# A change to a kernel

A Trainium2 kernel in raw Bass. Each change is traced through the code before it is run; then its result is given, and at the end why.

## The inputs

From the reference program:

~~~python
D_MODEL = 1024
BATCH = 1
SEQ = 256
DEPTH = 2
GRID_W = 64
CTX_LEN = 256
N_GROUPS = 4
GROUP_W = D_MODEL // N_GROUPS
HEADS = 4
HEAD_DIM = GROUP_W // HEADS
CHUNK = 128
DIFF_QK = HEAD_DIM // 2
ROT_HALF = DIFF_QK // 2
ROPE_THETA = 10000.0
Q_BLOCK = 128
D_FF = 2816
EPS = 1e-6
G_AU, G_AV, G_BX, G_BB, G_BC, G_CF, G_DQ, G_DK, G_DV = range(9)
IN_COLS = 9 * GROUP_W
KV_COL0 = G_DK * GROUP_W
DEPTH_2 = 1
MLSTM_HEADS = 4
MLSTM_DH = 128
MLSTM_W = MLSTM_HEADS * MLSTM_DH
MLSTM_GATES = 2 * 2 * MLSTM_HEADS
MLSTM_CHUNK = 128
ATTN_Q_HEADS = 8
ATTN_KV_HEADS = 2
ATTN_GROUP = ATTN_Q_HEADS // ATTN_KV_HEADS
ATTN_DH = 64
ATTN_Q_W = ATTN_Q_HEADS * ATTN_DH
ATTN_KV_W = ATTN_KV_HEADS * ATTN_DH
WINDOW = 128
ATTN_BLOCK = 128
ROPE_BASE = 10000.0
ROPE_AXIS_FREQS = ATTN_DH // 4
N_BRANCH = 2
IN_SIZES = (MLSTM_W, MLSTM_W, MLSTM_W, MLSTM_W, MLSTM_GATES,
            ATTN_Q_W, ATTN_KV_W, ATTN_KV_W, N_BRANCH * D_MODEL)
PEER_HEADS = 8
PEER_N_KEYS = 128
PEER_KEY_DIM = 256
def setup_inputs(seed=0):
    out = dict(first_inputs(seed))
    for name, value in second_inputs(seed + 1).items():
        if name != "x":
            out[name + "_2"] = value
    return out
def setup_inputs(seed=0):
    import zlib
    import numpy as np
    out = dict(_drawn_inputs(seed))
    spreads = {}
    factors = {'norm2_g': 2.895,
     'gmlp_bs': 5.136,
     'lambda_q1': 3.424,
     'lambda_q2': 4.065,
     'lambda_k2': 3.422,
     'subln_g': 4.718,
     'norm_mix_g_2': 2.935,
     'mlstm_norm_g_2': 17.555,
     'attn_q_norm_g_2': 8.0,
     'attn_k_norm_g_2': 8.0,
     'attn_sink_2': 8.0,
     'norm_ffn_g_2': 11.848}
    for name, (base, spread) in spreads.items():
        noise = np.random.default_rng([zlib.crc32(name.encode()), seed]).standard_normal(out[name].shape)
        drawn = base * np.exp(spread * noise) if base else spread * noise
        out[name] = __import__('jax').numpy.asarray(drawn.astype(out[name].dtype))
    for name, factor in factors.items():
        out[name] = (out[name] * factor).astype(out[name].dtype)
    return out
~~~

## The kernel

This version passes the check below. Parts that the changes do not touch are left out, as marked.

~~~python
import math
from contextlib import ExitStack
import numpy as np
import concourse.bass as bass
from concourse import mybir
F32 = mybir.dt.float32
F32R = mybir.dt.float32r
U32 = mybir.dt.uint32
ALU = mybir.AluOpType
ACT = mybir.ActivationFunctionType
AX_X = mybir.AxisListType.X
DEPTH = 2
EPS = 1e-6
NRAW = 4
# ... lines 15 to 24 left out
    def mark(self, *key):
        self.n += 1
        if key:
            self.values[key] = self.n
        return self.sem, 1
# ... lines 30 to 32 left out
    def then_inc(self, sem, n):
        return self
# ... lines 35 to 39 left out
    def wait_ge(self, signal, *key):
        if self.e is None:
            return
        n = signal.values[key]
        if self.passed.get(signal.name, 0) < n:
            self.passed[signal.name] = n
            self.e.wait_ge(signal.sem, n)
    def wait_sem(self, name, sem, n):
        if self.e is None:
            return
        if self.passed.get(name, 0) < n:
            self.passed[name] = n
            self.e.wait_ge(sem, n)
class Tensor(Engine):
    def mm(self, out, lhs, rhs, first, last, skip=False):
# ... lines 55 to 64 stand in the diff
        self.mm(out, ll, rh, False, False, skip)
        return self.mm(out, lh, rh, False, last, skip)
    def turn(self, out, src, eye):
        if self.e is None:
            return DRY
        return self.e.transpose(out, src, eye)
class Vector(Engine):
    def tt(self, out, a, b, op):
        return DRY if self.e is None else self.e.tensor_tensor(out, a, b, op)
    def ts(self, out, a, s0, s1, op0, op1=None):
        if self.e is None:
# ... lines 76 to 83 left out
    def copy(self, out, a):
        return DRY if self.e is None else self.e.tensor_copy(out, a)
# ... lines 86 to 89 left out
    def memset(self, out, v):
        return DRY if self.e is None else self.e.memset(out, v)
# ... lines 92 to 102 left out
    def copy(self, out, a, **kw):
        return DRY if self.e is None else self.e.activation(out, a, ACT.Copy, **kw)
class Ring:
    def __init__(self, at, names, until):
        self.at, self.n, self.names, self.until = list(at), 0, names, until
    def take(self, key, *release):
        i = self.at[self.n % len(self.at)]
        self.n += 1
        self.names[key] = i
        before = self.until.get(i)
        self.until[i] = release
        return i, before
def _fields(spec):
    at, out = 0, {}
    for name, n in spec:
        out[name] = (at, n)
# ... lines 119 to 125 stand in the diff
CST, NCST = _fields([("perm1", 128), ("cos1", 256), ("sin1", 256), ("dftn", 1024), ("cd", 128), ("sd", 128),
                     ("ws", 1024), ("bs", 512)])
CS2, NCS2 = _fields([("perm2", 128), ("cos2", 256), ("sin2", 256), ("cf", 512), ("cb", 512), ("win", 256),
                     ("sel", 512)])
class Box:
    pass
def weight_tiles(ins):
# ... lines 133 to 145 stand in the diff
            for what in fills_at(l, u):
                if what[0] == "four":
# ... lines 148 to 155 stand in the diff
            for m in range(8 * third, min(8 * third + 8, 22)):
                add(("wup", l, m), ins[f"wup{l}"][m])
                add(("wup", l, 22 + m), ins[f"wup{l}"][22 + m])
                if m == 0:
                    ada(l, 40, 48)
            n = 128 * min(8, 22 - 8 * third)
            for m in range(8):
                add(("wdn", l, third, m), ins[f"wdn{l}"][8 * third + m, :, 0:n], n)
                if third < 2:
                    ada(l + 1, 8 * third + m, 8 * third + m + 1)
    w2 = ins["win2"]
    ada(2, 16, 17)
    for i in (16, 17):
        add(("w2", i), w2[i], pool=2)
# ... lines 170 to 180 stand in the diff
        add(("wbr", m), ins["wbr2"][m])
    for m in range(8):
        add(("wout", 2, m), ins["wout2"][m])
    ada(2, 40, 41)
    for m in range(2):
        add(("wq", m), ins["wq2"][m])
    ada(2, 41, 48)
    for m in range(2, 16):
        add(("wq", m), ins["wq2"][m])
    for m in range(2):
        add(("keys", m), ins["keys2"][m], TILE, False)
    for m in range(128):
        add(("up", m), ins["ut2"][m], pool=1 if m >= 2 else False)
    for m in range(128):
        add(("down", m), ins["v2"][m])
# ... lines 196 to 213 left out
def ada_at(l, u):
    n = n_units(l)
    return 17 + 20 * u // n, 17 + 20 * (u + 1) // n
# ... lines 217 to 222 left out
def build(nc, ins, out):
    with ExitStack() as ctx:
        emit(nc, ctx, ins, out)
def emit(nc, ctx, ins, out):
    def sb(name, n, dt=F32, at=ctx):
        return at.enter_context(nc.sbuf_tensor(name, [128, n], dt))
    RAW = sb("RAW", NRAW * TILE)
    TH = sb("TH", NSPLIT * TILE, F32R)
    TL = sb("TL", NSPLIT * TILE, F32R)
    HXh = sb("HXh", 2048, F32R)
    HXl = sb("HXl", 2048, F32R)
    XX = sb("XX", 2048)
    PT = sb("P", NPAR)
# ... lines 236 to 242 stand in the diff
    HTl = sb("Hl", 4096, F32R, at=early)
    CT = sb("C", NCST, at=early)
    X = XT[:, :].rearrange("p (k t) -> p k t", k=8)
# ... lines 246 to 252 stand in the diff
    RT = [SQ[2][:, 0:256], SQ[2][:, 256:512]]
    layers = []
    for l in range(DEPTH):
        y, phase, temps = Box(), ExitStack(), ExitStack()
        y.MIX = sb(f"l{l}MIX", 4096, at=phase)[:, :].rearrange("p (k t) -> p k t", k=8)
        y.prob = [sb(f"l{l}prob{i}", 1024, at=temps) for i in range(2)]
        y.att = [sb(f"l{l}att{i}", 512, at=temps) for i in range(2)]
        y.attT = [sb(f"l{l}attT{i}", 512, at=temps) for i in range(2)]
        y.q, y.k, y.u, y.cv, y.o = (sb(f"l{l}{n}", 1024, at=temps)[:, :].rearrange("p (j t) -> p j t", j=2)
                                    for n in ("q", "k", "u", "cv", "o"))
        y.vd, y.va = (sb(f"l{l}{n}", 1024, at=temps)[:, :].rearrange("p (b c) -> p b c", b=4) for n in ("vd", "va"))
# ... lines 264 to 269 left out
        first = [t[:, :].rearrange("p (k t) -> p k t", k=4) for t in (HXh, HXl)]
        y.MIXh, y.MIXl = ([z[k // 4][:, k % 4, :] for k in range(8)] for z in zip(first, second))
# ... lines 272 to 304 left out
    early.close()
# ... lines 306 to 316 left out
    e.S = [upper(2048) for _ in range(2)]
# ... lines 318 to 329 left out
    PS = [ctx.enter_context(nc.psum_tensor(f"ps{i}", [128, 512], F32)) for i in range(8)]
    ADA_BANK = PS[7]
# ... lines 332 to 335 left out
    s_ring = [sem(f"ring_in{i}") for i in range(NRAW)]
    sems = {n: sem(n) for n in ("pe_done", "dve_done", "act_done", "pool_done")}
    values = {n: {} for n in sems}
    def par(name, a=0, b=None):
        at, n = PAR[name]
        return PT[:, at + a:at + (n if b is None else b)]
    def cst(name, a=0, b=None):
        at, n = (CST if name in CST else CS2)[name]
        return CT[:, at + a:at + (n if b is None else b)]
    eye, ones, iota = par("eye"), par("ones"), par("iota")
    order = weight_tiles(ins)
    at_tile = {t[0]: i for i, t in enumerate(order)}
    assert len(at_tile) == len(order)
    slot_of, user_of, before = {}, [None] * NSPLIT, {}
# ... lines 350 to 354 left out
    def raw(i):
        return RAW[:, (i % NRAW) * TILE:(i % NRAW) * TILE + order[i][2]]
# ... lines 357 to 360 left out
    def weights(i, n=128):
        return [v.rearrange("p (k m) -> p k m", m=n) for v in (high(i), low(i))]
    def adac(l, part, k, s):
# ... lines 364 to 368 left out
    def tensor_program(pe, s):
        P, D, A, G = s
        bank_until.clear()
        ring = [Ring(range(7), bank_of, bank_until)]
        squares = [0]
        def bank(key, *release):
            i, freed = ring[0].take(key, *release)
            if freed:
                pe.wait_ge(*freed)
            return PS[i]
        def fence(k):
# ... lines 380 to 409 stand in the diff
                pe.wait_ge(A, "square", squares[0])
                pe.mm(o[:, 0:t], lhs, SQ[square_in(tag, i)][:, 0:t], i == 0, i == n - 1)\
                    .then_inc(*P.mark("squared", squares[0]))
                squares[0] += 1
        def project(key, rhs, t, ready, *release):
            i = at_tile[key]
            split_done(i)
            o = bank(("z",) + key, *release)
            wh, wl = weights(i)
            for k in range(8):
                pe.wait_ge(*ready(k))
                last = pe.mm3(o[:, 0:t], (wh[:, k, :], wl[:, k, :]), rhs(k), k == 0, k == 7)
            last.then_inc(*P.mark("used", i))
        def project_two(keys, rhs, t, ready, *releases):
            two = [at_tile[key] for key in keys]
            o = []
            for i, key, release in zip(two, keys, releases):
                split_done(i)
                o.append(bank(("z",) + key, *release))
            for k in range(8):
                pe.wait_ge(*ready(k))
                for z, i in enumerate(two):
                    wh, wl = weights(i)
                    last = pe.mm3(o[z][:, 0:t], (wh[:, k, :], wl[:, k, :]), rhs(k), k == 0, k == 7)
# ... lines 434 to 437 left out
        def turn_rows(i, n, key, *release):
            pe.wait_ge(A, "tr", *key)
            o = bank(("row",) + key, *release)
            for tb in range(n):
                c = slice(128 * tb, 128 * tb + 128)
                last = pe.turn(o[:, c], TR[i][:, c], eye)
            last.then_inc(*P.mark("row", *key))
        ada(0, 0, 2)
        stats(("n1", 0), 8, 512, ones)
        ada(0, 2, 16)
        for l, y in enumerate(layers):
# ... lines 449 to 453 left out
            pe.mm(o[:, 0:2], ones[0:32, :], nlam_lp[0:32, :], True, True).then_inc(*P.mark("lam", l))
            if l:
                stats(("n1", l), 8, 512, ones)
# ... lines 457 to 466 left out
            def rope(name, j):
# ... lines 468 to 470 left out
                pe.mm(o[:, 0:256], cst("perm1"), src[:, j, 0:256], True, True).then_inc(*P.mark("rp", l, name, j))
# ... lines 472 to 483 left out
            def scores(n):
# ... lines 485 to 488 left out
                for mp in range(2):
                    o = bank(("s", l, n, mp), A, "exp", l, n, mp)
                    r = r0 + 32 * mp
                    last = pe.mm_at(o[:, 0:cols], y.q[r:r + 32, j, 256 * st + 128 * qb:256 * st + 128 * qb + 128],
                                    y.k[r:r + 32, j, k0:k0 + cols], (r, 0))
                last.then_inc(*P.mark("s", l, n))
            def fill(what):
                if what[0] == "mix_a":
# ... lines 497 to 499 left out
                    for tb in range(NTB):
                        for hh in range(2):
                            hd = 2 * j + hh
                            last = pe.mm(o[64 * hh:64 * hh + 64, 128 * tb:128 * tb + 128],
# ... lines 504 to 511 left out
                elif what[0] == "four2":
# ... lines 513 to 515 left out
                    for c in range(2):
                        last = pe.mm(o[:, :], y.fc[:, 2 * st + c, 128 * j:128 * j + 128],
# ... lines 518 to 521 left out
                    pe.mm(o[:, 0:256], cst("cd"), y.PQ[j][:, 0:256], True, False)
                    pe.mm(o[:, 0:256], cst("sd"), y.PQ[j][:, 256:512], False, True)\
# ... lines 524 to 530 left out
            for n, (st, qb, hd) in enumerate(units):
# ... lines 532 to 534 left out
                for c in range(nk):
                    last = pe.turn(o[:, 128 * c:128 * c + 128], y.att[n % 2][:, 128 * c:128 * c + 128], eye)
# ... lines 537 to 541 left out
                ada(l, *ada_at(l, n))
# ... lines 543 to 546 left out
                for c in range(nk):
                    tb = c + (0 if st == 0 else 2)
                    last = pe.mm(o[r0:r0 + 64, 0:128], y.vd[:, tb, 64 * hd:64 * hd + 64],
                                 y.attT[n % 2][:, 128 * c:128 * c + 128], c == 0, c == nk - 1)
                last.then_inc(*P.mark("o", l, n))
            for j in range(2):
                ada(l, 37 + j, 38 + j)
                stats(("o", l, j), 1, T, par("blk64"))
# ... lines 555 to 564 left out
            stats(("n2", l), 8, T, ones)
# ... lines 566 to 568 left out
            for third in range(3):
# ... lines 570 to 578 left out
                for i in range(8):
                    key = ("wdn", l, third, i)
                    w = at_tile[key]
                    split_done(w)
                    o = bank(("z",) + key, D, "res2", l, third, i)
                    wh, wl = weights(w)
                    for k, mm_ in enumerate(ms):
                        pe.wait_ge(D, "mid_low", l, mm_)
                        last = pe.mm3(o[:, 0:T], (wh[:, k, :], wl[:, k, :]),
# ... lines 588 to 592 left out
        stats(("final",), 8, 256, ones)
# ... lines 594 to 596 left out
        stats(("n1", 2), 8, 512, ones)
# ... lines 598 to 602 left out
        split_done(w)
        wh, wl = weights(w, 16)
        for g in range(4):
            o = bank(("gate_row", g), D, "gate_row", g, 1)
            for k in range(8):
                c = slice(4 * g, 4 * g + 4)
                pe.wait_ge(*h1(k))
                last = pe.mm3(o[0:4, :], (wh[:, k, c], wl[:, k, c]), (Hh[:, k, :], Hl[:, k, :]), k == 0, k == 7)
            last.then_inc(*P.mark("gate_row", g))
        P.note("used", w)
        def head_stats(c):
            stats(("head", c), 1, 512 if c == 4 else 256, par("blk64"))
        def head_rope(c):
# ... lines 616 to 618 left out
            pe.mm(o[:, 0:256], cst("perm2"), src, True, True).then_inc(*P.mark("hr", c))
# ... lines 620 to 636 left out
        def scores2(n):
# ... lines 638 to 641 left out
            pe.mm_at(o[:, :], m.qa[r:r + 64, c, 128 * qb:128 * qb + 128], m.ka[r:r + 64, :], (r, 0))\
                .then_inc(*P.mark("s2", n))
        def recur5(d):
            pe.wait_ge(D, "rec_cols", d)
            o = bank(("rec", d), D, "rec_t", d)
            for tb in range(4):
                last = pe.turn(o[:, 4 * tb:4 * tb + 4], m.spare[4 * d + 3][:, 128 * tb:128 * tb + 128], eye[0:4, 0:4])
# ... lines 649 to 664 left out
        for n, (c, kv, qb) in enumerate(a_units):
            pe.wait_ge(D, "att2", n)
            o = bank(("turn2", n), A, "attT2", n)
            for kc in range(4):
                last = pe.turn(o[:, 128 * kc:128 * kc + 128], m.prob[n % 3][:, 128 * kc:128 * kc + 128], eye)
# ... lines 670 to 681 left out
            for kc in range(4):
                last = pe.mm(o[r:r + 64, 0:128], m.vt[:, kc, 64 * kv:64 * kv + 64],
# ... lines 684 to 687 left out
        def lstm_scores(hd):
# ... lines 689 to 691 left out
            for tb in range(4):
                if tb % 2 == 0:
                    o = bank(("ls", hd, tb // 2), D, "weighed", hd, 1)
                last = pe.mm(o[:, 256 * (tb % 2):256 * (tb % 2) + 256], m.km[:, hd, 128 * tb:128 * tb + 128],
# ... lines 696 to 698 left out
        def row(hd, d):
# ... lines 700 to 702 left out
            pe.mm(o[:, :], cst("sel", 128 * hd, 128 * hd + 128)[0:4, :], m.keep[d][0:4, :], True, True)\
# ... lines 704 to 706 left out
        for hd in range(4):
            for d in range(2):
# ... lines 709 to 717 left out
                for which, c0 in (("num", 0), ("den", 256)):
                    for i, tb in enumerate((2, 3, 0, 1)):
                        lo, hi, _ = seen(d, tb)
                        lhs = m.vm[:, tb, 128 * hd:128 * hd + 128] if which == "num" else ones
                        last = pe.mm(o[:, c0 + lo:c0 + hi], lhs, m.PP[d][:, 256 * tb + lo:256 * tb + hi],
# ... lines 723 to 726 left out
        for z in range(2):
            stats(("lstm", z), 1, 512, ones)
        fence("merge")
        for mm_ in range(8):
# ... lines 731 to 734 left out
            split_done(w)
            wh, wl = weights(w)
            o = bank(("z", "wbr", mm_), D, "merged_a", mm_)
            for k in range(8):
                pe.wait_ge(D, "branch_low", k)
                last = pe.mm3(o[:, 256 * (k // 4):256 * (k // 4) + 256], (wh[:, k, :], wl[:, k, :]),
# ... lines 741 to 744 left out
                    lambda k: (D, "merge_low", k), D, "res1", 2, i)
        def hx(k):
            return e.HX[0][:, k, :], e.HX[1][:, k, :]
        def h3(k):
            return G, "h_low", "m2", 2, k
        stats(("n2", 2), 8, 256, ones)
        ada(2, 40, 41)
        project_two([("wq", 0), ("wq", 1)], hx, 256, h3, (A, "pq", 0), (A, "pq", 1))
        fence("experts")
        ada(2, 41, 48)
        for c in range(2, 16):
# ... lines 756 to 762 stand in the diff
                    o = bank(("ks", tb, q4), A, "ks", tb, q4)
                    for z in range(4):
                        c = 4 * q4 + z
                        last = pe.mm(o[:, 128 * z:128 * z + 128], e.q[:, c, 128 * tb:128 * tb + 128],
                                     raw(w)[:, 128 * (c % 8):128 * (c % 8) + 128], True, True)
                    last.then_inc(*P.mark("ks", tb, q4))
            P.note("used", w)
        u_ring, rest = Ring(range(3), bank_of, bank_until), Ring(range(3, 7), bank_of, bank_until)
        def up(lo, hi):
            ring[0] = u_ring
            for a in range(lo, hi):
                project(("up", a), hx, 256, h3, A, "gelu", a)
            ring[0] = rest
        def turn_choice(tb):
            pe.wait_ge(D, "chosen", tb)
            o = bank(("choice", tb), D, "choice", tb, 2)
            for z, v in enumerate((e.idA, e.idB, e.gsm)):
                last = pe.turn(o[:, 128 * z:128 * z + 128], v, eye)
# ... lines 781 to 788 left out
        for q in range(64):
# ... lines 790 to 794 left out
            for yy in range(4):
                c = slice(128 * yy, 128 * yy + 128)
                last = pe.mm(o[:, c], ob[:, c], oa[:, c], True, True)
# ... lines 798 to 801 left out
        for a in range(128):
            w = at_tile["down", a]
            split_done(w)
# ... lines 805 to 811 left out
        for tb in range(2):
            for half in range(2):
                o = bank(("turn_out", tb, half), A, "out", tb, half)
                pe.wait_ge(D, "added", 7)
                for z in range(4):
                    last = pe.turn(o[:, 128 * z:128 * z + 128], e.XP[:, 4 * half + z, 128 * tb:128 * tb + 128], eye)
# ... lines 818 to 826 left out
    def scalar_program(act, s):
        P, D, A, G = s
# ... lines 829 to 837 left out
        def highs(upto):
            while done[0] <= min(upto, len(order) - 1):
                i = done[0]
                done[0] += 1
                if not order[i][3]:
                    continue
                act.wait_sem(f"ring_in{i % NRAW}", s_ring[i % NRAW], 16 * (i // NRAW + 1))
                if before[i] is not None:
                    act.wait_ge(P, "used", before[i])
                act.copy(high(i), raw(i)).then_inc(*A.mark("high", i))
        def ada(b, lo, hi):
            for i in range(lo, hi):
                if i == 0:
# ... lines 851 to 866 stand in the diff
            for i, src in enumerate(srcs):
                j, n = square_in(tag, i), squares[0]
                if j in square_user:
                    act.wait_ge(P, "squared", square_user[j])
                act.act(SQ[j][:, 0:t], src, ACT.Square).then_inc(*A.mark("square", n))
                square_user[j] = n
                squares[0] += 1
            act.wait_ge(P, "squared", squares[0] - 1)
            if divided[0]:
                act.wait_ge(D, "rstd", *divided[0])
            divided[0] = tag
            act.act(STD[:, 0:t], ps("ss", *tag)[:, 0:t], ACT.Sqrt, bias=epsc, scale=1.0 / div)\
# ... lines 879 to 894 left out
        for l, y in enumerate(layers):
# ... lines 896 to 964 left out
            for n, (st, qb, hd) in enumerate(units):
# ... lines 966 to 974 left out
                ada(l, *ada_at(l, n))
# ... lines 976 to 989 left out
            for third in range(3):
                ms = range(8 * third, min(8 * third + 8, 22))
                for mm_ in ms:
# ... lines 993 to 1001 left out
                    act.copy(o, ps("z", "wup", l, mm_)[:, 0:T], scale=par(f"fconv{l}", 3 * mm_ + 1, 3 * mm_ + 2))\
# ... lines 1003 to 1048 left out
        def exps2(n):
# ... lines 1050 to 1058 left out
            act.act(es, par("sink", hd, hd + 1), ACT.Exp, bias=mx).then_inc(*A.mark("sink2", n))
# ... lines 1060 to 1106 left out
        for hd in range(4):
            for d in range(2):
                for tb in range(4):
                    n = 8 * hd + 4 * d + tb
                    lo, hi, _ = seen(d, tb)
                    dd = m.DD[n % 3]
                    act.wait_ge(D, "decay", n)
                    act.act(dd[:, lo:hi], dd[:, lo:hi], ACT.Exp).then_inc(*A.mark("decay", n))
# ... lines 1115 to 1160 left out
        def up(lo, hi):
            for a in range(lo, hi):
# ... lines 1163 to 1173 left out
        for q in range(64):
# ... lines 1175 to 1177 left out
            for yy in range(3):
                tk = 4 * q + yy
                last = act.act(oa[:, 128 * yy:128 * yy + 128], iota, ACT.Abs, scale=-1.0, bias=e.iA[:, tk:tk + 1])
                last.then_inc(*A.mark("apart", q, yy))
            act.wait_ge(A, "apart", q, 2)
            act.act(oa[:, 0:384], oa[:, 0:384], ACT.Relu, scale=-1.0, bias=ones[:, 0:1]).then_inc(*A.mark("hot_a", q))
# ... lines 1184 to 1197 left out
    def vector_program(dve, s):
        P, D, A, G = s
# ... lines 1200 to 1202 left out
            D.note("fence", k)
            for other in (P, A, G):
                dve.wait_ge(other, "fence", k)
        def used(*key):
            return "used", at_tile[key]
        def lows(upto):
            while done[0] <= min(upto, len(order) - 1):
                i = done[0]
                done[0] += 1
                if order[i][3] and not order[i][4]:
                    dve.wait_ge(A, "high", i)
# ... lines 1214 to 1224 stand in the diff
                    dve.wait_ge(P, "adac", b, g)
                    dve.tt(ADAS[b % 2][:, 8 * g:8 * g + 8].rearrange("p (m c) -> p m c", c=2),
                           ps("adac", b, g)[:, 0:8].rearrange("p (m c) -> p m c", c=2),
                           bias.rearrange("p (m o) -> p m o", o=1).to_broadcast([128, 4, 2]), ALU.add)\
                        .then_inc(*D.mark("ada", b, g))
        def scales(tag, l, name, part, slot):
            o = MOD[:, 16 * slot:16 * slot + 16].rearrange("p (m c) -> p m c", c=2)
            src = ADAS[l % 2][:, 16 * part:16 * part + 16].rearrange("p (m c) -> p m c", c=2)
            dve.wait_ge(D, "ada", l, 2 * part + 1)
            dve.ts(o, src, 1.0, None, ALU.add).then_inc(*D.mark("scale1", *tag))
            dve.wait_ge(D, "scale1", *tag)
            dve.tt(o, o, par(name).rearrange("p (m o) -> p m o", o=1).to_broadcast([128, 8, 2]), ALU.mult)\
                .then_inc(*D.mark("scale", *tag))
        def stats(tag, t):
# ... lines 1239 to 1241 left out
            dve.recip(RSTD[:, 0:t], STD[:, 0:t]).then_inc(*D.mark("rstd", *tag))
        def modulated(tag, l, slot, shift, t, streams):
# ... lines 1244 to 1247 left out
            for k in range(8):
# ... lines 1249 to 1251 left out
                dve.tt(v, X[:, k, 0:t], RSTD[:, 0:t], ALU.mult).then_inc(*D.mark("h_norm", *tag, k))
                dve.wait_ge(D, "h_norm", *tag, k)
                for st in streams:
                    vs = v[:, 256 * st:256 * st + 256]
                    dve.ts(vs, vs, MOD[:, 16 * slot + 2 * k + st:16 * slot + 2 * k + st + 1], adac(l, shift, k, st),
                           ALU.mult, ALU.add).then_inc(*D.mark("h_mod", *tag, k, st))
        def residual(key, o, l, row, gate, streams):
            for st in streams:
                x = X[:, row, 256 * st:256 * st + 256]
                last = dve.stt(x, o[:, 256 * st:256 * st + 256], adac(l, gate, row, st), x, ALU.mult, ALU.add)
                last.then_inc(*D.mark(*(key if st == streams[-1] else ())))
        def conv_taps(key, o, src, w, n):
            ov, sv = o.rearrange("p (s t) -> p s t", t=256), src.rearrange("p (s t) -> p s t", t=256)
            dve.stt(ov[:, :, 1:256], sv[:, :, 0:255], w(0), ov[:, :, 1:256], ALU.mult, ALU.add)\
                .then_inc(*D.mark(*key, "before"))
            dve.wait_ge(D, *key, "before")
# ... lines 1268 to 1273 stand in the diff
        ada(0, 2, 16)
        dve.wait_sem("x_in", s_x, 16)
        for l, y in enumerate(layers):
            lam_init = 0.8 - 0.6 * math.exp(-0.3 * l)
            strs, units = streams_of(l), units_of(l)
            T = 256 * len(strs)
            NTB = T // 128
            scales(("m1", l), l, f"n1g{l}", 1, 0)
            lm = par(f"lam{l}")
            dve.tt(nlam_lp[0:32, :], lm[0:32, 0:2], lm[0:32, 2:4], ALU.mult).then_inc(*D.mark("lp", l))
            dve.wait_ge(A, "le", l)
            dve.tt(nlam, nlam_le[:, 1:2], nlam_le[:, 0:1], ALU.subtract).then_inc(*D.mark("nlam0", l))
            dve.wait_ge(D, "nlam0", l)
            dve.ts(nlam, nlam, -lam_init, None, ALU.add).then_inc(*D.mark("nlam", l))
            dve.ts(sg, par(f"subln{l}"), 1.0 - lam_init, None, ALU.mult).then_inc(*D.mark("sg", l))
# ... lines 1289 to 1362 left out
            def fill(what):
# ... lines 1364 to 1383 left out
                elif what[0] == "gate":
# ... lines 1385 to 1391 left out
                    if g == 4:
                        bx, o = y.bx[:, j, 0:T], y.cv[:, j, 0:T]
                        def tap(i):
                            return par(f"sconv{l}", 3 * j + i, 3 * j + i + 1)
# ... lines 1396 to 1407 left out
            for n in range(len(units)):
# ... lines 1409 to 1414 left out
                ada(l, *ada_at(l, n))
# ... lines 1416 to 1418 left out
            for j in range(2):
# ... lines 1420 to 1422 left out
                dve.stt(y.MIX[:, 6 + j, 0:T], y.o[:, j, 0:T], sg, RSTD[:, 0:T], ALU.mult, ALU.mult)\
# ... lines 1424 to 1429 left out
            for k in range(8):
                dve.wait_ge(A, "mix_high", l, k)
                dve.tt(y.MIXl[k][:, 0:T], y.MIX[:, k, 0:T], y.MIXh[k][:, 0:T].bitcast(F32), ALU.subtract)\
# ... lines 1433 to 1443 left out
            for third in range(3):
                ms = range(8 * third, min(8 * third + 8, 22))
                for mm_ in ms:
# ... lines 1447 to 1451 left out
                    def tap(i):
                        return par(f"fconv{l}", 3 * mm_ + i, 3 * mm_ + i + 1)
# ... lines 1454 to 1462 left out
                    dve.tt(y.MIDl[:, mm_ % 8, 0:T], o, y.MIDh[:, mm_ % 8, 0:T].bitcast(F32), ALU.subtract)\
# ... lines 1464 to 1474 left out
        for k in range(8):
            dve.stt(X[:, k, 0:256], X[:, k, 0:256], par("finalg", k, k + 1), RSTD[:, 0:256], ALU.mult, ALU.mult)\
# ... lines 1477 to 1487 left out
        for g in range(4):
# ... lines 1489 to 1492 left out
            for half in range(2):
                src = o[:, 256:512] if half == 0 else o[:, 0:256]
                dve.ts(v[:, 256 * half:256 * half + 256], src[:, ::-1] if d else src, par("gbias", g, g + 1)[0:4, :],
                       None, ALU.add).then_inc(*D.mark("gate_row", g, half))
        def head_norm(c):
# ... lines 1498 to 1501 left out
            dve.stt(dst, dst, par("kg" if c == 4 else "qg"), RSTD[:, 0:t], ALU.mult, ALU.mult)\
# ... lines 1503 to 1528 left out
        def softmax2(n):
# ... lines 1530 to 1542 left out
            dve.stt(mx, mx, SCALE2, par("sink", hd, hd + 1), ALU.mult, ALU.max).then_inc(*D.mark("max2_sink", n))
            dve.wait_ge(D, "max2_sink", n)
            dve.ts(mx, mx, -1.0, None, ALU.mult).then_inc(*D.mark("max2", n))
        def normal2(n):
# ... lines 1547 to 1549 left out
            dve.tt(rc, sm, es, ALU.add).then_inc(*D.mark("sum2", n))
            dve.wait_ge(D, "sum2", n)
# ... lines 1552 to 1560 left out
        def recurrence(d, step):
# ... lines 1562 to 1566 left out
            elif step == 2:
# ... lines 1568 to 1570 left out
                dve.tt(gf, gf, t1, ALU.subtract).then_inc(*D.mark("rec_f", d))
# ... lines 1572 to 1574 left out
                dve.tt(gi, gi, t2, ALU.subtract).then_inc(*D.mark("rec_i", d))
# ... lines 1576 to 1620 left out
        def times(hd, d, tb):
            n = 8 * hd + 4 * d + tb
            lo, hi, cut = seen(d, tb)
            dd = m.DD[n % 3]
            o = m.PP[d][:, 256 * tb + lo:256 * tb + hi]
# ... lines 1626 to 1629 left out
            dve.stt(o, ps("ls", hd, tb // 2)[:, 256 * (tb % 2) + lo:256 * (tb % 2) + hi], SCALE3, dd[:, lo:hi],
# ... lines 1631 to 1649 left out
        last = None
        for hd in range(4):
            for d in range(2):
                for tb in range(4):
                    n = 8 * hd + 4 * d + tb
                    lo, hi, _ = seen(d, tb)
# ... lines 1656 to 1659 left out
                    dve.ts(m.DD[n % 3][:, lo:hi], m.RB[d][:, lo:hi], m.cT[:, 16 * d + 4 * tb + hd:16 * d + 4 * tb + hd + 1],
# ... lines 1661 to 1671 left out
        for z in range(2):
            stats(("lstm", z), 512)
            dve.wait_ge(D, "rstd", "lstm", z)
            for hd in (2 * z, 2 * z + 1):
                v = m.mT[:, hd, :]
                dve.stt(v, v, par("mng", hd, hd + 1), RSTD[:, 256 * (hd % 2):256 * (hd % 2) + 256], ALU.mult, ALU.mult)\
# ... lines 1678 to 1684 left out
        for k in range(8):
            dve.wait_ge(A, "branch_high", k)
            dve.tt(m.BRl[:, k, :], m.mT[:, k, :] if k < 4 else m.aT[:, k - 4, :], m.BRh[:, k, :].bitcast(F32),
                   ALU.subtract).then_inc(*D.mark("branch_low", k))
        for mm_ in range(8):
# ... lines 1690 to 1702 left out
            dve.tt(m.MGl[:, mm_, :], o, m.MGh[:, mm_, :].bitcast(F32), ALU.subtract).then_inc(*D.mark("merge_low", mm_))
# ... lines 1704 to 1729 left out
        def pick(tb):
# ... lines 1731 to 1753 left out
            dve.tt(g3, c3, c3[:, :, 0:1].to_broadcast([128, 8, 16]), ALU.subtract).then_inc(*D.mark("above", tb))
# ... lines 1755 to 1761 left out
            for z, f, to in ((0, fa, e.idA), (1, fb, e.idB)):
# ... lines 1763 to 1765 left out
                io = iota[:, 0:16].rearrange("p (o j) -> p o j", o=1).to_broadcast([128, 128, 16])
# ... lines 1767 to 1796 left out
        for q in range(64):
# ... lines 1798 to 1801 left out
            for yy in range(3):
                tk = 4 * q + yy
                dve.ts(ob[:, 128 * yy:128 * yy + 128], iota, e.iB[:, tk:tk + 1], e.gT[:, tk:tk + 1], ALU.is_equal,
# ... lines 1805 to 1809 left out
        for a in range(129):
            if a < 128:
# ... lines 1812 to 1814 left out
                dve.tt(e.WP[a % 3][1], e.GG[:, a, :], e.WP[a % 3][0].bitcast(F32), ALU.subtract)\
# ... lines 1816 to 1819 left out
        for k in range(8):
            o = e.XP[:, k, :]
            dve.stt(o, ps("y", k // 2)[:, 256 * (k % 2):256 * (k % 2) + 256], adac(2, 5, k, 0), o, ALU.mult, ALU.add)\
                .then_inc(*D.mark("added", k))
    def gpsimd_program(pool, s):
        P, D, A, G = s
# ... lines 1826 to 1830 left out
        def lows(upto):
            while done[0] <= min(upto, len(order) - 1):
                i = done[0]
                done[0] += 1
                if order[i][3] and order[i][4]:
# ... lines 1836 to 1838 left out
                    pool.tt(low(i), raw(i), high(i).bitcast(F32), ALU.subtract).then_inc(*G.mark("low", i))
        def low_rows(tag, t, dst, streams):
            for k in range(8):
                pool.wait_ge(A, "h_high", *tag, k)
                pool.wait_ge(D, "h_mod", *tag, k, streams[-1])
                pool.tt(dst[0][:, k, 0:t], VT[k % 2][:, 0:t], dst[1][:, k, 0:t].bitcast(F32), ALU.subtract)\
                    .then_inc(*G.mark("h_low", *tag, k))
        pool.wait_sem("par_in", s_par, 16)
        for l in range(DEPTH):
            lows(at_tile["wada", l, 16] + AHEAD)
            low_rows(("m1", l), 512, (Hl, Hh), [0, 1])
            lows(at_tile["wada", l, 39] + AHEAD)
# ... lines 1851 to 1863 left out
        for q in range(64):
            oa, ob = e.oh[q % 4]
            tk = 4 * q + 3
            if q > 3:
                pool.wait_ge(P, "gates", q - 4)
            pool.ts(oa[:, 384:512], iota, e.iA[:, tk:tk + 1], None, ALU.is_equal).then_inc(*G.mark("hot_a4", q))
            pool.ts(ob[:, 384:512], iota, e.iB[:, tk:tk + 1], e.gT[:, tk:tk + 1], ALU.is_equal, ALU.mult)\
                .then_inc(*G.mark("hot_b4", q))
        G.note("lent")
    def sync_program(sp, s):
        P, D, A, G = s
# ... lines 1875 to 1881 stand in the diff
            if key == ("win", 1, 12):
                for sig in (D, A):
                    sp.wait_ge(sig, "x2_free", 1)
                sp.e.dma_start(X[:, :, 256:512], ins["ctx2t"].rearrange("p (k t) -> p k t", k=8)).then_inc(s_ctx2, 16)
            if key == ("wup", 1, 2):
                for sig in (P, D, A):
                    sp.wait_ge(sig, "cst_free", 1)
                sp.e.dma_start(CT[:, 0:NCS2], ins["cs2"]).then_inc(s_cs2, 16)
            if i >= NRAW:
                last = i - NRAW
                if not order[last][3]:
# ... lines 1893 to 1895 left out
                if first_down + AHEAD <= i < first_down + AHEAD + NRAW:
                    for sig in (P, D, A, G):
                        sp.wait_ge(sig, "lent")
            sp.e.dma_start(raw(i), src).then_inc(s_ring[i % NRAW], 16)
# ... lines 1900 to 1904 left out
        return [Signal(n, sems[n], values[n]) for n in ("pe_done", "dve_done", "act_done", "pool_done")]
# ... lines 1906 to 1918 left out
    def _(e_):
        vector_program(Vector(e_), real)
    @block.scalar
    def _(e_):
        scalar_program(Scalar(e_), real)
    @block.gpsimd
    def _(e_):
        gpsimd_program(Vector(e_), real)
def _cols(v):
    return np.ascontiguousarray(v.reshape(-1, 128).T)
def _tiles(w, cols=128):
# ... lines 1930 to 1935 stand in the diff
        at, n = (CST if name in CST else CS2)[name]
        (c if name in CST else c2)[:v.shape[0], at:at + n] = v.reshape(v.shape[0], n)
    p = np.arange(128)
    t = np.arange(256)
    row, col = (t // 64).astype(np.float32), (t % 64).astype(np.float32)
    d = p % 32
    j = d % 16
    perm = np.zeros((128, 128), np.float32)
    perm[np.where(j < 8, p + 8, p - 8), p] = np.where(j < 8, -1.0, 1.0)
    put("perm1", perm)
    inv = (np.float32(10000.0) ** (-np.arange(0, 16, 2, dtype=np.float32) / np.float32(16))).astype(np.float32)
    ang = np.where((d // 16 == 0)[:, None], row[None, :], col[None, :]) * inv[j % 8][:, None]
    put("cos1", np.cos(ang.astype(np.float32)))
    put("sin1", np.sin(ang.astype(np.float32)))
    d = p % 64
    perm = np.zeros((128, 128), np.float32)
    perm[np.where(d < 32, p + 32, p - 32), p] = np.where(d < 32, -1.0, 1.0)
    put("perm2", perm)
    inv = (np.float32(10000.0) ** (-np.arange(16, dtype=np.float32) / np.float32(16))).astype(np.float32)
    i = d % 32
    ang = np.where((i < 16)[:, None], row[None, :], col[None, :]) * inv[i % 16][:, None]
    put("cos2", np.cos(ang.astype(np.float32)))
    put("sin2", np.sin(ang.astype(np.float32)))
    n = np.arange(256)
    th = 2 * np.pi * ((n[:, None] * n[None, :]) % 256) / 256
    cs = np.concatenate([np.cos(th), np.sin(th)], axis=1) / 16
    put("dftn", cs.reshape(2, 128, 512).transpose(1, 0, 2).reshape(128, 1024).astype(np.float32))
    n = np.arange(64)
# ... lines 1964 to 1966 left out
    put("cd", z.astype(np.float32))
    z = np.zeros((128, 128))
    z[:64, :64] = z[64:, 64:] = -np.sin(th) / 8
    put("sd", z.astype(np.float32))
    s = 128 * np.arange(2)[None, :, None] + p[:, None, None]
    put("cf", (t[None, None, :] >= s).astype(np.float32).reshape(128, 512))
    put("cb", (t[None, None, :] <= s).astype(np.float32).reshape(128, 512))
    q, k = p[:, None], p[None, :]
    win = np.concatenate([np.where(k + 128 - q <= 128, 0.0, -1e30), np.where(q + 128 - k <= 128, 0.0, -1e30)], axis=1)
    put("win", win.astype(np.float32))
    sel = np.zeros((4, 4, 128), np.float32)
    for r in range(4):
        sel[r, r, :] = 1.0
    put("sel", sel.reshape(4, 512))
    return c, c2
def kernel(**inputs):
    import concourse.bacc as _bacc
    from concourse.bass_utils import run_bass_kernel_spmd as _run
    v = {k: np.asarray(a) for k, a in inputs.items()}
    pa = np.zeros((128, NPAR), np.float32)
    def put(name, a):
        at, n = PAR[name]
        pa[:a.shape[0], at:at + n] = a.reshape(a.shape[0], n)
    put("eye", np.eye(128, dtype=np.float32))
# ... lines 1991 to 1997 stand in the diff
    put("finalg", _cols(v["final_g"]))
    for l in range(DEPTH):
        put(f"bada{l}", _cols(v["b_ada"][l]))
        put(f"n1g{l}", _cols(v["norm1_g"][l]))
        put(f"n2g{l}", _cols(v["norm2_g"][l]))
        put(f"sconv{l}", v["sconv_w"][l].reshape(3, 2, 128).transpose(2, 1, 0))
        put(f"subln{l}", np.concatenate([v["subln_g"][l]] * 2)[:, None])
        put(f"fconv{l}", v["ffn_conv_w"][l].reshape(3, 22, 128).transpose(2, 1, 0))
        put(f"lam{l}", np.stack([v[n][l] for n in ("lambda_q1", "lambda_q2", "lambda_k1", "lambda_k2")], axis=1))
    put("bada2", _cols(v["b_ada_2"][0]))
    put("n1g2", _cols(v["norm_mix_g_2"][0]))
    put("n2g2", _cols(v["norm_ffn_g_2"][0]))
    put("gbias", v["b_mgates_2"][0].reshape(4, 4).T)
    put("mng", _cols(v["mlstm_norm_g_2"][0]))
    put("qg", np.concatenate([v["attn_q_norm_g_2"][0]] * 2)[:, None])
    put("kg", np.concatenate([v["attn_k_norm_g_2"][0]] * 2)[:, None])
    put("sink", np.tile(v["attn_sink_2"][0], (128, 1)))
    def toks(a):
        return a.reshape(256, 8, 128).transpose(2, 1, 0)
    c1, c2 = _constants()
    at, n = CST["ws"]
    c1[:, at:at + n] = v["gmlp_ws"].transpose(3, 0, 1, 2).reshape(128, 1024)
    at, n = CST["bs"]
    c1[:, at:at + n] = np.repeat(v["gmlp_bs"].reshape(2, 2, 2, 1, 128), 64, axis=3).reshape(2, 2, 128, 128)\
        .transpose(2, 0, 1, 3).reshape(128, 512)
    arr = {"par": pa, "cst": c1, "cs2": c2}
# ... lines 2024 to 2037 stand in the diff
    arr["wg2"] = w[:, 2048:2064].reshape(8, 128, 16).transpose(1, 0, 2).reshape(128, 128)
    arr["wbr2"] = _tiles(np.concatenate([v["w_branch_m_2"][0], v["w_branch_a_2"][0][qo]], axis=0))
    arr["wout2"] = _tiles(v["w_out_2"][0])
    arr["wq2"] = _tiles(v["peer_w_query_2"][0])
    arr["keys2"] = v["peer_sub_keys_2"][0].reshape(2, 8, 128, 128).transpose(0, 3, 1, 2).reshape(2, 128, 1024)
    arr["ut2"] = np.ascontiguousarray(v["peer_u_2"][0].reshape(128, 128, 8, 128).transpose(0, 3, 2, 1)
                                      .reshape(128, 128, 1024))
    arr["v2"] = np.ascontiguousarray(v["peer_v_2"][0].reshape(128, 128, 1024))
    nc = _bacc.Bacc("TRN2", target_bir_lowering=False, num_devices=1)
    feeds, args = {}, {}
    for name, a in arr.items():
        a = np.ascontiguousarray(a)
# ... lines 2050 to 2055 left out
~~~

## The check

Each version is built for the chip and then run in the instruction-level simulator with its race detector on. The run must end, and the outputs must be finite and agree with the reference within bounds. A version can fail by a data race, a semaphore race, a deadlock, NaN or inf, wrong values, a read of memory that it has not written, or a refusal by the build. The simulator fills memory that was never written with NaN and refuses most reads of bytes that still belong to an earlier tile. The race detector takes semaphore waits and drains, with what follows from them, as order. Queue order serves between TensorE's matmuls and transposes, except in the row-tile case below; on another engine it does not order a compute instruction's write after an earlier compute instruction's read, whatever the distance. It also counts as data races, when nothing orders them, two engines on one PSUM bank and 32-partition quadrant, reads included; two matmuls from different row tiles of one tiling mode into one bank and quadrant; and two Pool instructions in which different Q7 cores both read or both write the same 16 partitions, the cores being counted from each operand's start partition. A wait on an engine's compute instruction covers its earlier compute instructions. Most reads of SBUF or PSUM bytes last written under another tensor's name are refused, padding included.

## Change 1, to the kernel above

~~~diff
--- before.py
+++ after.py
@@ -55,10 +55,10 @@
         if self.e is None:
             return DRY
         return self.e.matmul(out, lhs, rhs, start=first, stop=last, skip_group_check=skip)
-    def mm_at(self, out, lhs, rhs, at):
+    def mm_at(self, out, lhs, rhs, at, first=True, last=True):
         if self.e is None:
             return DRY
-        return self.e.matmul(out, lhs, rhs, start=True, stop=True, tile_position=at)
+        return self.e.matmul(out, lhs, rhs, start=first, stop=last, tile_position=at)
     def mm3(self, out, lhs, rhs, first, last, skip=False):
         (lh, ll), (rh, rl) = lhs, rhs
         self.mm(out, lh, rl, first, False, skip)
@@ -119,7 +119,7 @@
         at += n
     return out, at
 PAR, NPAR = _fields(
-    [("eye", 128), ("ones", 128), ("blk64", 128), ("iota", 128), ("sum2", 2), ("c1", 16), ("c2", 16), ("finalg", 8)]
+    [("eye", 128), ("ones", 128), ("blk64", 128), ("iota", 128), ("pick8", 8), ("c1", 16), ("c2", 16), ("finalg", 8)]
     + [(f"{n}{l}", k) for l in range(DEPTH) for n, k in
        (("bada", 48), ("n1g", 8), ("n2g", 8), ("sconv", 6), ("subln", 1), ("fconv", 66), ("lam", 4))]
     + [("bada2", 48), ("n1g2", 8), ("n2g2", 8), ("gbias", 4), ("mng", 4), ("qg", 1), ("kg", 1), ("sink", 8)])
@@ -133,13 +133,13 @@
     order = []
     def add(key, src, n=TILE, split=True, pool=False):
         order.append((key, src, n, split, pool and len(order) % pool == 0))
-    def ada(b, lo, hi, pool=False):
+    def ada(b, lo, hi):
         for i in range(lo, hi):
-            add(("wada", b, i), ins[f"wada{b}"][i], pool=pool)
+            add(("wada", b, i), ins[f"wada{b}"][i], split=False)
     ada(0, 0, 16)
     for l in range(DEPTH):
         win, n = ins[f"win{l}"], n_units(l)
-        ada(l, 16, 17, 2 if l else False)
+        ada(l, 16, 17)
         for i in (0, 1, 2, 3, 12, 13, 14, 15, 16, 17):
             add(("win", l, i), win[i], pool=2)
         for u in range(n):
@@ -148,8 +148,8 @@
                     add(("win", l, 10 + what[1]), win[10 + what[1]], pool=2)
                 if what[0] == "gate":
                     add(("win", l, 2 * what[1] + what[2]), win[2 * what[1] + what[2]], pool=2)
-            ada(l, *ada_at(l, u), 2)
-        ada(l, 37, 40, 2)
+            ada(l, *ada_at(l, u))
+        ada(l, 37, 40)
         for i in range(8):
             add(("wout", l, i), ins[f"wout{l}"][i])
         for third in range(3):
@@ -170,11 +170,11 @@
     add(("wg",), ins["wg2"], 128, pool=2)
     for i in (18, 19, 20, 21):
         add(("w2", i), w2[i], pool=2)
-    ada(2, 17, 18, 2)
+    ada(2, 17, 18)
     for u in range(16):
         add(("w2", M_TILES[u]), w2[M_TILES[u]], pool=2)
-        ada(2, 18 + u, 19 + u, 2)
-    ada(2, 34, 40, 2)
+        ada(2, 18 + u, 19 + u)
+    ada(2, 34, 40)
     for m in range(8):
         add(("w2", 22 + m), w2[22 + m])
         add(("w2", 30 + m), w2[30 + m])
@@ -236,7 +236,7 @@
     ADAS = [sb(f"ADA{i}", 96) for i in range(2)]
     MOD = sb("MOD", 64)
     SM = sb("SM", 56)
-    CC = sb("CC", 32, F32R)
+    AROW = [sb(f"AROW{i}", 128) for i in range(2)]
     early = ExitStack()
     XT = sb("X", 4096, at=early)
     HTh = sb("Hh", 4096, F32R, at=early)
@@ -246,7 +246,7 @@
     Hh = HTh[:, :].rearrange("p (k t) -> p k t", k=8)
     Hl = HTl[:, :].rearrange("p (k t) -> p k t", k=8)
     SQ = [sb(f"SQ{i}", 512, at=early) for i in range(3)]
-    STD, RSTD, arow = (sb(n, 512, at=early) for n in ("STD", "RSTD", "AROW"))
+    STD, RSTD = (sb(n, 512, at=early) for n in ("STD", "RSTD"))
     epsc, SC, nlam_lp, nlam_le, nlam, sg = (SM[:, a:b] for a, b in
                                             ((0, 1), (8, 24), (24, 26), (26, 28), (28, 29), (29, 30)))
     VT = TR = SQ[0:2]
@@ -380,30 +380,31 @@
             P.note("fence", k)
             for other in (D, A, G):
                 pe.wait_ge(other, "fence", k)
+        def loaded(i):
+            pe.wait_sem(f"ring_in{i % NRAW}", s_ring[i % NRAW], 16 * (i // NRAW + 1))
         def split_done(i):
             pe.wait_ge(G if order[i][4] else D, "low", i)
         def ada(b, lo, hi):
             for i in range(lo, hi):
-                w = at_tile["wada", b, i]
+                w, g = at_tile["wada", b, i], i // 4
                 if i == 0:
-                    pe.wait_ge(D, "cc_low", b)
-                split_done(w)
-                if i % 4 == 0 and (b or i):
-                    pe.wait_ge(A, "arow", *((b, i // 4 - 1) if i else (b - 1, 11)))
-                wh, wl = weights(w)
-                o = ADA_BANK[0:4, 128 * (i % 4):128 * (i % 4) + 128]
-                for k in range(8):
-                    c = CC[:, 4 * k:4 * k + 4]
-                    pe.mm(o, c, wl[:, k, :], k == 0, False)
-                    last = pe.mm(o, c, wh[:, k, :], False, k == 7)
+                    pe.wait_ge(D, "ada_zero")
+                    pe.wait_ge(A, "sc", b)
+                loaded(w)
+                if i % 4 == 0 and 12 * b + g > 3:
+                    pe.wait_ge(A, "arow", *divmod(12 * b + g - 4, 12))
+                c0 = 128 * (g % 4)
+                for kk in range(2):
+                    k = 2 * (i % 4) + kk
+                    for z in range(4):
+                        last = pe.mm_at(ADA_BANK[32 * z:32 * z + 2, c0:c0 + 128], SC[:, 2 * k:2 * k + 2],
+                                        raw(w)[:, 512 * kk + 128 * z:512 * kk + 128 * z + 128], (0, 32 * z),
+                                        k == 0, k == 7)
                 last.then_inc(*P.mark("used", w))
                 if (g := columns_after(i)) is not None:
                     pe.wait_ge(A, "arow", b, g)
                     t = bank(("adac", b, g), D, "ada", b, g)
-                    for z in range(4):
-                        last = pe.mm(t[:, 2 * z:2 * z + 2], arow[0:4, 128 * z:128 * z + 128], par("sum2")[0:4, :],
-                                     True, True)
-                    last.then_inc(*P.mark("adac", b, g))
+                    pe.mm(t[:, 0:8], AROW[g % 2][:, :], par("pick8"), True, True).then_inc(*P.mark("adac", b, g))
         def stats(tag, n, t, lhs):
             o = bank(("ss",) + tag, A, "std", *tag)
             for i in range(n):
@@ -756,7 +757,7 @@
             project(("wq", c), hx, 256, h3, A, "pq", c)
         for half in range(2):
             w = at_tile["keys", half]
-            pe.wait_sem(f"ring_in{w % NRAW}", s_ring[w % NRAW], 16 * (w // NRAW + 1))
+            loaded(w)
             pe.wait_ge(A, "pq", 15)
             for tb in range(2):
                 for q4 in (2 * half, 2 * half + 1):
@@ -851,16 +852,14 @@
                     if b:
                         act.wait_ge(P, *used("wada", b - 1, 47))
                     act.act(SC, par(["c1", "c1", "c2"][b]), ACT.Silu).then_inc(*A.mark("sc", b))
-                    act.wait_ge(A, "sc", b)
-                    c4 = CC[:, :].rearrange("p (k h) -> p k h", h=2)
-                    act.copy(c4[:, :, 0:1], SC.rearrange("p (k o) -> p k o", o=1)).then_inc(*A.mark("cc_high", b))
                 highs(at_tile["wada", b, i] + AHEAD)
                 if i % 4 == 3:
                     g = i // 4
                     act.wait_ge(P, *used("wada", b, i))
-                    if b or g:
-                        act.wait_ge(P, "adac", *((b, g - 1) if g else (b - 1, 11)))
-                    act.copy(arow[0:4, :], ADA_BANK[0:4, :]).then_inc(*A.mark("arow", b, g))
+                    if 12 * b + g > 1:
+                        act.wait_ge(P, "adac", *divmod(12 * b + g - 2, 12))
+                    act.copy(AROW[g % 2][:, :], ADA_BANK[:, 128 * (g % 4):128 * (g % 4) + 128])\
+                        .then_inc(*A.mark("arow", b, g))
         def stats(tag, srcs, t, div, *ready):
             if ready:
                 act.wait_ge(*ready)
@@ -1214,11 +1213,6 @@
                     dve.tt(low(i), raw(i), high(i).bitcast(F32), ALU.subtract).then_inc(*D.mark("low", i))
         def ada(b, lo, hi):
             for i in range(lo, hi):
-                if i == 0:
-                    dve.wait_ge(A, "cc_high", b)
-                    c4 = CC[:, :].rearrange("p (k h) -> p k h", h=2)
-                    dve.tt(c4[:, :, 1:2], SC.rearrange("p (k o) -> p k o", o=1), c4[:, :, 0:1].bitcast(F32),
-                           ALU.subtract).then_inc(*D.mark("cc_low", b))
                 lows(at_tile["wada", b, i] + AHEAD)
                 if (g := columns_after(i)) is not None:
                     bias = par(["bada0", "bada1", "bada2"][b], 4 * g, 4 * g + 4)
@@ -1268,6 +1262,7 @@
             dve.stt(ov[:, :, 0:255], sv[:, :, 1:256], w(2), ov[:, :, 0:255], ALU.mult, ALU.add)\
                 .then_inc(*D.mark(*key))
         dve.wait_sem("par_in", s_par, 16)
+        dve.memset(ADA_BANK[:, :], 0.0).then_inc(*D.mark("ada_zero"))
         dve.memset(epsc, EPS).then_inc(*D.mark("eps"))
         ada(0, 0, 2)
         stats(("n1", 0), 512)
@@ -1875,7 +1870,7 @@
         sp.e.dma_start(PT[:, :], ins["par"]).then_inc(s_par, 16)
         first_down = at_tile["down", 0]
         for i, (key, src, n, split, by_pool) in enumerate(order):
-            if i == 3:
+            if i == 0:
                 sp.e.dma_start(XT[:, :], ins["xt"]).then_inc(s_x, 16)
             if i == 18:
                 sp.e.dma_start(CT[:, :], ins["cst"]).then_inc(s_cst, 16)
@@ -1930,6 +1925,8 @@
     k, n = w.shape
     return np.ascontiguousarray(w.reshape(k // 128, 128, n // cols, cols).transpose(2, 1, 0, 3)
                                 .reshape(n // cols, 128, (k // 128) * cols))
+def _pairs(w):
+    return np.ascontiguousarray(w.reshape(4, 2, 128, 12, 512).transpose(3, 0, 2, 1, 4).reshape(48, 128, 1024))
 def _constants():
     c, c2 = np.zeros((128, NCST), np.float32), np.zeros((128, NCS2), np.float32)
     def put(name, v):
@@ -1991,7 +1988,7 @@
     put("ones", np.ones((128, 128), np.float32))
     p_ = np.arange(128)
     put("blk64", (p_[:, None] // 64 == p_[None, :] // 64).astype(np.float32))
-    put("sum2", np.array([[1, 0], [1, 0], [0, 1], [0, 1]], np.float32))
+    put("pick8", (p_[:, None] == (32 * (np.arange(8) // 2) + np.arange(8) % 2)[None, :]).astype(np.float32))
     put("iota", np.tile(np.arange(128, dtype=np.float32), (128, 1)))
     put("c1", np.stack([_cols(v["c"][0]), _cols(v["c_ctx"])], axis=2))
     put("c2", np.stack([_cols(v["c_2"][0]), _cols(v["c_ctx_2"])], axis=2))
@@ -2024,14 +2021,14 @@
     arr["xt"] = np.concatenate([toks(v["x"][0]), toks(v["ctx"][0])], axis=2).reshape(128, 4096)
     arr["ctx2t"] = toks(v["ctx_2"][0]).reshape(128, 2048)
     for l in range(DEPTH):
-        arr[f"wada{l}"] = _tiles(v["w_ada"][l])
+        arr[f"wada{l}"] = _pairs(v["w_ada"][l])
         arr[f"win{l}"] = _tiles(v["w_in"][l])
         arr[f"wout{l}"] = _tiles(v["w_out"][l])
         arr[f"wup{l}"] = _tiles(v["ffn_w_up"][l])
         wd = np.zeros((3072, 1024), np.float32)
         wd[:2816] = v["ffn_w_down"][l]
         arr[f"wdn{l}"] = wd.reshape(3, 8, 128, 8, 128).transpose(0, 3, 2, 1, 4).reshape(24, 128, 1024)
-    arr["wada2"] = _tiles(v["w_ada_2"][0])
+    arr["wada2"] = _pairs(v["w_ada_2"][0])
     w = v["w_in_2"][0]
     qo = np.concatenate([np.arange(64 * h, 64 * h + 64) for c in range(4) for h in (c, c + 4)])
     arr["win2"] = _tiles(np.concatenate([w[:, 0:2048], w[:, 2064:2576][:, qo], w[:, 2576:]], axis=1))
~~~

### Trace

1. The hunks, in order.
- `mm_at` gains `first`, `last`; the defaults keep the old callers.
- `PAR`: `sum2` (2 columns) becomes `pick8` (8).
- `weight_tiles`, three hunks: `wada` tiles get `split=False` and lose `pool`.
- `CC` is replaced by `AROW[0..1]`, 128 columns each, in `ctx`; `arow` leaves `early`.
- PE `ada`: `loaded(w)`, waits on `ada_zero`, `sc` and `arow` of group G−4 (G = 12b+g); 8 matmuls per tile into `ADA_BANK` = `PS[7]`; one `pick8` matmul.
- `keys`: the same wait through `loaded`.
- ACT `ada`: `cc_high` goes; all 128 partitions of one 128-column range are copied to `AROW[g % 2]`.
- DVE: `cc_low` goes; a memset of `ADA_BANK` is added.
- SP: the `xt` load moves to `i == 0`.
- Host: `_pairs`, `pick8`.

2. Layout. `_pairs` views w[1024, 6144] as (a=4, kk=2, p, g=12, 512) and transposes to (g, a, p, kk, 512). Tile i = 4g+a holds rows 128(2a+kk)+p and columns 512g.., with kk at offset 512·kk. PE uses `k = 2 * (i % 4) + kk`, which matches. `SC[:, 2k:2k+2]` is the (k, stream) pair of `c1`, stacked on axis 2. Output partition 32z+s, column m holds feature 512g+128z+m for stream s. `pick8` column j selects partition 32(j//2)+j%2, so `t[m, 2z+s]` fits DVE's `(m c)` view with bias column 4g+z. The arithmetic agrees.

3. Accumulation bits. For group g, k=0 issues `start` once per quadrant z. The Trainium skill, page "PSUM — Partial Sum Buffer", says this flag clears written-bits, not data, over the bank times the quadrants written. So z=1 leaves z=0's bits alone. k=1..7 span tiles 4g..4g+3 with other matmuls between them, but `Ring(range(7))` and the later rings use banks 0–6. Group g+1 starts after k=7 of g, so no open group loses its bits. Whether the group check accepts a group spread over tiles is not printed; no finding rests on it.

4. Operand legality. All four matmuls are at row 0 with K=128, so one row tile; column positions 0/32/64/96 equal the output start partitions. `SC`, `raw(w)`, `AROW` and `pick8` are fp32 SBUF; the memset is a 4-byte DVE write to PSUM. Legal.

5. Unwritten reads. ACT reads partitions 0–127 of `ADA_BANK`, where matmuls write only 32z..32z+1. The memset writes the remainder under the name `ps7`. PE waits on `ada_zero` at `i == 0`, and ACT waits on `used` of tile 4g+3, so memset → PE → ACT. The zeros times `pick8` zeros stay finite. `AROW` is written whole before `pe.wait_ge(A, "arow", b, g)` lets the `pick8` matmul read it.

6. `AROW` reuse. ACT writing `AROW[g % 2]` for G waits on `adac` of G−2, the last reader of that buffer. With 12 groups per block the parity carries across b: (1,0) waits on `divmod(10, 12)` = (0,10). Closed by that wait.

7. `SC`. PE now reads it directly after `A "sc" b`. The rewrite for b+1 waits on `used("wada", b, 47)`, marked on PE's last read. The old DVE reader is gone along with its wait. The Silu's `par_in` wait sits in lines left out and is unchanged.

8. Bank 7 between PE writes and ACT reads. The old code had, at `i % 4 == 0`, `pe.wait_ge(A, "arow", b, i // 4 - 1)`: PE did not write the bank until ACT had copied the previous group out. The new line is
`if i % 4 == 0 and 12 * b + g > 3: pe.wait_ge(A, "arow", *divmod(12 * b + g - 4, 12))`.
It guards the same columns only: G and G−4 share `c0`. Running it by hand for b=0:
- i=0..3: PE writes columns 0:128, quadrants 0–3, and marks `used` of tile 3.
- ACT at i=3 waits on that mark, then reads `ADA_BANK[:, 0:128]`, all four quadrants.
- PE at i=4: G=1, not above 3, so no `arow` wait. `loaded(4)` waits on `ring_in0` ≥ 32, then PE writes columns 128:256 of the same bank in quadrants 0–3.
Is that write ordered after ACT's read? The ring wait follows SP's reload of slot 0, which depends on the use of tile 0, not on ACT's copy at i=3. ACT's copy in turn waits on `adac` of G−2 only when G>1, and nothing makes it wait for tile 4.

9. One other path could close this: `pe.wait_ge(A, "arow", b, g)` under `columns_after(i)`. If `columns_after(3)` were 0, PE would wait for the copy before tile 4. The definition is left out and is not guessed. The printed evidence points to a lag: the passing code kept a separate wait on `arow` g−1 at `i % 4 == 0`, which would be redundant without a lag, and a helper shared by PE and DVE while ACT tests `i % 4 == 3` directly suggests a different index. The four-way column rotation and the two `AROW` buffers also serve only an overlap of write and copy. With any lag, tile 4's matmuls and the copy of group 0 are unordered. The same PSUM page states that two engines on one bank and quadrant collide even at disjoint columns, and the check counts this as a data race. The pattern repeats at later groups: a middle trip, (1,5), waits on (1,1), not (1,4).

10. Remaining places. With `split=False`, SP frees a `RAW` slot through the branch `if not order[last][3]`, whose body is left out; PE marks `used` for each such tile, as needed. Deadlock? ACT's `highs(i + AHEAD)` skips unsplit tiles, but a split tile j behind an unsplit tile j−4 needs that tile used by PE before it loads. In `ada(0, 2, 16)` ACT at i reaches tile i+AHEAD, and tile 17 is the first split one, needing tile 13 used. If AHEAD is large, ACT blocks there before marking an `arow` that PE awaits for `adac`. `AHEAD` is not printed, so this stays open; it would arise after the access in step 8. The split slot map (`slot_of`, `before`) is unprinted too. The earlier `xt` load has its own semaphore `s_x`. While `early` is open, SBUF shrinks: +1024+24−128−2048 bytes per partition.

11. Weighing. Values, initialisation, `SC` and `AROW` close on printed lines. The one printed protection of bank 7 at bank level was weakened to column level, and the first exposure is tile 4 against the copy of group 0, early in the run. It is unordered on every schedule unless `columns_after` has no lag. A build refusal or a deadlock rests on unseen lines and ranks lower. The forecast is a data race, a PSUM bank conflict between TensorE and ScalarE on `ps7`.

Verdict before the run: it fails with a data race (chance of passing: 20 in 100).

### Result

The version failed with a data race.

~~~text
PsumBankConflict: PSUM bank conflict (core 0): Activation READ(ps7) and the earlier PE WRITE(ps7) both use PSUM bank 7, partitions 0-31, and nothing orders them: the earlier instruction is PE instruction #53 and engine Activation is only synchronized with PE instructions through #40.
Prior Instruction I-1454 :  PE Matmult out=[dt.float32@ps7_set+128:[[512, 2], [1, 128]]] in=[dt.float32@RAW_set+1536:[[4096, 128], [1, 128]], dt.float32@SM_set+14:[[56, 128], [1, 2]]] start_tensor_calc=False stop_tensor_calc=False tile_size=(128, 32) tile_position=(0, 0) 
Current Instruction I-21361 : ACT Activation wait:S[pe_done]>=12 out=[dt.float32@AROW0_set:[[128, 128], [1, 128]]] in=[dt.float32@ps7_set:[[512, 128], [1, 128]], 0, 1, 0] func=ActivationFunctionType.Copy  update:S[act_done]++1
~~~

## Trying a fix

Step 8 found it: PE #53 is tile 5 writing `ps7` columns 128:256, while the copy into `AROW0`, synchronized only through #40 (tile 3), reads columns 0:128. A repair can make each group's first write wait for the previous group's `arow`; `divmod` carries this across blocks.

~~~diff
--- before.py
+++ after.py
@@ -392,6 +392,6 @@
                     pe.wait_ge(A, "sc", b)
                 loaded(w)
-                if i % 4 == 0 and 12 * b + g > 3:
-                    pe.wait_ge(A, "arow", *divmod(12 * b + g - 4, 12))
+                if i % 4 == 0 and 12 * b + g > 0:
+                    pe.wait_ge(A, "arow", *divmod(12 * b + g - 1, 12))
                 c0 = 128 * (g % 4)
                 for kk in range(2):
~~~

Every PE write of a new group now follows the copy of the group before, and the copy already follows `used` of its last tile, so bank 7 alternates in both directions. The wait is the one the passing kernel had; the copy needs only `adac` of G-2. The new risk is a cycle: ACT runs `highs` ahead before the copy, and an unsplit tile frees its slot only after PE. It needs a large `AHEAD`, which SBUF space makes unlikely. Chance of passing: 82 in 100.

The patched version passed the check.

The patched version passed, so the order holds and no cycle showed in the simulator; it was not run on a chip. The patch cures the fault. It gives up the overlap of a group's first writes with the previous copy, which leaves the column rotation without use. The forecast's cycle rests on left-out lines: the slot-freeing branch and `AHEAD`, whose link to SBUF space is a guess.

## Why change 1 failed

The deciding rule is in the message, and the Trainium skill, page "PSUM — Partial Sum Buffer", agrees: two engines on one bank and quadrant collide even at disjoint columns. Before the change, PE's wait on `arow` of `i // 4 - 1` protected the whole bank. By that page a chip raises `PSUM_COLLISION` and returns wrong reads when the accesses overlap in time (not run).

The trace in hindsight. Step 8 decided it and holds. Step 9 rested on the left-out `columns_after` and inferred a lag; the message confirms one, since a matmul of group 1 is unordered with the copy. Its remark that the two `AROW` buffers serve only the overlap of write and copy is wrong: ACT's copy of G also waits on `used` of the group's last tile, which PE issues after the `pick8` matmul of G−1, so the second buffer serves no overlap here. The verdict does not rest on that remark. The reported write is in tile 5, where step 8 traced tile 4; both belong to group 1. Steps 3 and 10 left the group check open, and `AHEAD` and the slot map on unprinted lines; the build accepted the kernel, and the patched version, unchanged there, passed the check and shows no deadlock in the simulator.

To carry over. When a change gives two engines different column ranges of one PSUM bank and quadrant, check that the waits order each access with all of the other engine's accesses to that bank and quadrant, not just with those to the same columns.
